# Gate, pool, conv-output and FFN projections moved to the row layout, with activations transposed back between stages

A Trainium2 kernel in Tile, reviewed for correctness before it was run.

## The reference

~~~python
import jax, jax.numpy as jnp
from jax import lax
import numpy as np
D_MODEL = 2048
BATCH = 1
SEQ = 256
DEPTH = 1
N_META = 16
POOL_WIDTH = D_MODEL
POOL_WINDOWS = (2, 4, 8, 16)
N_POOL_GROUPS = len(POOL_WINDOWS)
POOL_GROUP = POOL_WIDTH // N_POOL_GROUPS
CONV_WIDTH = D_MODEL
CONV_K = 3
N_BRANCHES = 2
FFN_HIDDEN = ((8 * D_MODEL // 3 + 255) // 256) * 256
IN_PROJ_WIDTH = POOL_WIDTH + 3 * CONV_WIDTH + N_BRANCHES * D_MODEL
EPS = 1e-6
kernel_name = "hybrid_pool_shortconv_gated_block"
def rms_norm(x, g):
    xf = x.astype(jnp.float32)
    y = xf * lax.rsqrt(jnp.mean(xf * xf, axis=-1, keepdims=True) + EPS)
    return (y * g.astype(jnp.float32)).astype(x.dtype)
def causal_multiscale_pool(u):
    b, l, _ = u.shape
    ug = u.reshape(b, l, N_POOL_GROUPS, POOL_GROUP).astype(jnp.float32)
    c = jnp.concatenate([jnp.zeros((b, 1, N_POOL_GROUPS, POOL_GROUP), jnp.float32),
                         jnp.cumsum(ug, axis=1)], axis=1)
    t1 = jnp.arange(1, l + 1, dtype=jnp.float32)
    outs = []
    for gi, w in enumerate(POOL_WINDOWS):
        cg = c[:, :, gi]
        c_lag = jnp.pad(cg, ((0, 0), (w - 1, 0), (0, 0)))[:, :l]
        win_sum = cg[:, 1:] - c_lag
        count = jnp.minimum(t1, jnp.float32(w))[None, :, None]
        outs.append(win_sum / count - ug[:, :, gi])
    return jnp.stack(outs, axis=2).astype(u.dtype)
def causal_depthwise_conv(v, w):
    l = v.shape[1]
    vp = jnp.pad(v, ((0, 0), (CONV_K - 1, 0), (0, 0)))
    return sum(w[k][None, None, :] * vp[:, k:k + l] for k in range(CONV_K))
def setup_inputs(seed: int = 0) -> dict:
    key = jax.random.key(seed)
    ks = jax.random.split(key, 16)
    f32 = jnp.float32
    nrm = lambda k, shape, scale: jax.random.normal(k, shape, f32) * scale
    return {
        "x": nrm(ks[0], (BATCH, SEQ, D_MODEL), 1.0),
        "meta_tokens": nrm(ks[1], (N_META, D_MODEL), 1.0),
        "norm_mix_g": 1.0 + nrm(ks[2], (D_MODEL,), 0.02),
        "w_in": nrm(ks[3], (D_MODEL, IN_PROJ_WIDTH), D_MODEL ** -0.5),
        "b_gate": nrm(ks[4], (N_BRANCHES * D_MODEL,), 0.02),
        "pool_w": nrm(ks[5], (N_POOL_GROUPS, POOL_GROUP, POOL_GROUP), POOL_GROUP ** -0.5),
        "pool_scale": 1.0 + nrm(ks[6], (POOL_WIDTH,), 0.02),
        "conv_w": nrm(ks[7], (CONV_K, CONV_WIDTH), CONV_K ** -0.5),
        "conv_out_w": nrm(ks[8], (CONV_WIDTH, D_MODEL), CONV_WIDTH ** -0.5),
        "w_o": nrm(ks[9], (D_MODEL, D_MODEL), D_MODEL ** -0.5),
        "norm_ffn_g": 1.0 + nrm(ks[10], (D_MODEL,), 0.02),
        "w_gate_up": nrm(ks[11], (D_MODEL, 2 * FFN_HIDDEN), D_MODEL ** -0.5),
        "w_down": nrm(ks[12], (FFN_HIDDEN, D_MODEL), FFN_HIDDEN ** -0.5),
        "norm_final_g": 1.0 + nrm(ks[13], (D_MODEL,), 0.02),
    }
def reference(x, meta_tokens, norm_mix_g, w_in, b_gate, pool_w, pool_scale, conv_w,
              conv_out_w, w_o, norm_ffn_g, w_gate_up, w_down, norm_final_g):
    b = x.shape[0]
    meta = jnp.broadcast_to(meta_tokens[None].astype(x.dtype), (b, N_META, D_MODEL))
    h = jnp.concatenate([meta, x], axis=1)
    splits = np.cumsum([POOL_WIDTH, CONV_WIDTH, CONV_WIDTH, CONV_WIDTH, D_MODEL]).tolist()
    for _ in range(DEPTH):
        hn = rms_norm(h, norm_mix_g)
        proj = hn @ w_in
        u, gb_in, gc_in, v_in, ga_lin, gbr_lin = jnp.split(proj, splits, axis=-1)
        pooled = causal_multiscale_pool(u)
        y_a = jnp.einsum("blgc,gcd->blgd", pooled, pool_w).reshape(b, -1, POOL_WIDTH)
        y_a = y_a * pool_scale
        y_b = (gb_in * causal_depthwise_conv(gc_in * v_in, conv_w)) @ conv_out_w
        gates = jax.nn.sigmoid(jnp.concatenate([ga_lin, gbr_lin], axis=-1) + b_gate)
        g_a, g_b = jnp.split(gates, 2, axis=-1)
        h = h + (g_a * y_a + g_b * y_b) @ w_o
        hn = rms_norm(h, norm_ffn_g)
        gate, up = jnp.split(hn @ w_gate_up, 2, axis=-1)
        h = h + (jax.nn.silu(gate) * up) @ w_down
    out = rms_norm(h, norm_final_g)
    return out[:, N_META:]
_drawn_inputs = setup_inputs
def setup_inputs(seed=0):
    import zlib
    import numpy as np
    out = dict(_drawn_inputs(seed))
    spreads = {}
    factors = {'norm_mix_g': 2.862,
     'b_gate': 8.0,
     'pool_scale': 26.689,
     'norm_ffn_g': 14.405,
     'norm_final_g': 7.683}
    for name, (base, spread) in spreads.items():
        noise = np.random.default_rng([zlib.crc32(name.encode()), seed]).standard_normal(out[name].shape)
        drawn = base * np.exp(spread * noise) if base else spread * noise
        out[name] = __import__('jax').numpy.asarray(drawn.astype(out[name].dtype))
    for name, factor in factors.items():
        out[name] = (out[name] * factor).astype(out[name].dtype)
    return out
~~~

## The kernel before

This version passed the check below.

~~~python
from contextlib import ExitStack
import concourse.bass as bass
import concourse.tile as tile
from concourse import mybir
from concourse._compat import with_exitstack
from concourse.masks import make_identity
F32 = mybir.dt.float32
F32R = mybir.dt.float32r
AF = mybir.ActivationFunctionType
ALU = mybir.AluOpType
PSUM = bass.MemoryType.PSUM
P = 128
D = 2048
KT = D // P
NMETA = 16
SEQ = 256
T = NMETA + SEQ
HALO = 2
NH = SEQ + HALO
WINDOWS = (2, 4, 8, 16)
GT = KT // len(WINDOWS)
FF = 5632
FT = FF // P
EPS = 1e-6
CH = 8
HEAD = CH // 2
LOADS_AHEAD = 4
SPLITS_AHEAD = 2
BW = 4
BC = BW * P
NC = D // BC
NB = SEQ // P
C_GMIX, C_BGATE, C_PSCALE, C_CONV, C_GFFN = 0, 16, 48, 64, 112
NCONST = 128
@with_exitstack
def block_kernel(ctx: ExitStack, tc: tile.TileContext, xT, xn, gfin, consts, weights, out):
    nc = tc.nc
    one = ctx.enter_context(tc.tile_pool(name="one", bufs=1))
    apool = ctx.enter_context(tc.tile_pool(name="apool", bufs=FT))
    wraw = ctx.enter_context(tc.tile_pool(name="wraw", bufs=5))
    whi = ctx.enter_context(tc.tile_pool(name="whi", bufs=3))
    wlo = ctx.enter_context(tc.tile_pool(name="wlo", bufs=3))
    tmp = ctx.enter_context(tc.tile_pool(name="tmp", bufs=1))
    ps = ctx.enter_context(tc.tile_pool(name="ps", bufs=8, space=PSUM))
    scope = ExitStack()
    spool = scope.enter_context(tc.tile_pool(name="spool", bufs=KT))
    xall = one.tile([P, KT, T], F32, name="xall", tag="stream")
    cst = one.tile([P, NCONST], F32, name="cst")
    ones = one.tile([P, P], F32, name="ones")
    ident = one.tile([P, P], F32, name="ident")
    nc.gpsimd.dma_start(out=cst, in_=consts)
    nc.vector.memset(ones, 1.0)
    def col(base, j):
        return cst[:, base + j : base + j + 1]
    def bank():
        return ps.tile([P, 512], F32, name="acc")
    def ring(name, n=SEQ):
        return tmp.tile([P, n], F32, name=name, tag="ring", bufs=10)
    def keep(name, slot):
        return tmp.tile([P, NH], F32, name=name, tag=f"keep{slot}")
    dummy = bank()
    for _ in range(WARM):
        nc.tensor.matmul(out=dummy[:, :P], lhsT=ones, rhs=ones, start=True, stop=True)
    make_identity(nc, ident)
    raws, splits = {}, {}
    n_chunks = weights.shape[0]
    def load(c, eng=None, parts=1):
        raw = wraw.tile([P, CH * P], F32, name="raw")
        step = CH * P // parts
        for s in range(0, CH * P, step):
            (eng or nc.sync).dma_start(out=raw[:, s : s + step], in_=weights[c, :, s : s + step])
        raws[c] = raw
    def split_weights(c, parts=1):
        raw = raws.pop(c)
        hi = whi.tile([P, CH * P], F32R, name="hi")
        lo = wlo.tile([P, CH * P], F32R, name="lo")
        step = CH * P // parts
        for s in range(0, CH * P, step):
            q = slice(s, s + step)
            nc.scalar.copy(out=hi[:, q], in_=raw[:, q])
            nc.vector.tensor_tensor(out=lo[:, q], in0=raw[:, q], in1=hi[:, q], op=ALU.subtract)
        splits[c] = hi, lo
    state = {"tile": 0, "loaded": 0, "split": 0}
    def advance(c):
        while state["loaded"] < min(c + LOADS_AHEAD + 1, n_chunks):
            load(state["loaded"])
            state["loaded"] += 1
        while state["split"] < min(c + SPLITS_AHEAD + 1, n_chunks):
            split_weights(state["split"])
            state["split"] += 1
    def next_tile():
        c, i = divmod(state["tile"], CH)
        if i == 0:
            advance(c)
            splits.pop(c - 1, None)
        state["tile"] += 1
        hi, lo = splits[c]
        return hi[:, i * P : (i + 1) * P], lo[:, i * P : (i + 1) * P]
    def next_block():
        c, i = divmod(state["tile"], CH)
        assert i % BW == 0
        if i == 0:
            advance(c)
            splits.pop(c - 1, None)
        state["tile"] += BW
        hi, lo = splits[c]
        return hi[:, i * P : (i + BW) * P], lo[:, i * P : (i + BW) * P]
    def mm_rows(p, a, b, block, first, last):
        hi, lo = block
        t = slice(b * P, (b + 1) * P)
        nc.tensor.matmul(out=p, lhsT=a[:, 0, t], rhs=hi, start=first, stop=False)
        nc.tensor.matmul(out=p, lhsT=a[:, 0, t], rhs=lo, start=False, stop=False)
        nc.tensor.matmul(out=p, lhsT=a[:, 1, t], rhs=hi, start=False, stop=last)
    def rows(acts, held=0):
        ps_ = [bank() for _ in range(NB)]
        n = len(acts)
        for k in range(n - held):
            blk = next_block()
            for b in range(NB):
                mm_rows(ps_[b], acts[k], b, blk, k == 0, k == n - 1)
        kept = []
        for k in range(n - held, n):
            kept.append(next_block())
            mm_rows(ps_[0], acts[k], 0, kept[-1], k == 0, k == n - 1)
        for k, blk in zip(range(n - held, n), kept):
            mm_rows(ps_[1], acts[k], 1, blk, k == 0, k == n - 1)
        return ps_
    def mm_pair(p, a, off, first, last):
        hi, lo = next_tile()
        nc.tensor.matmul(out=p, lhsT=hi, rhs=a[:, :, off : off + SEQ], start=first, stop=False)
        nc.tensor.matmul(out=p[:, :SEQ], lhsT=lo, rhs=a[:, 0, off : off + SEQ], start=False, stop=last)
    def mm_flat(p, a, off, n, first, last):
        hi, lo = next_tile()
        p = p[:, :n]
        nc.tensor.matmul(out=p, lhsT=hi, rhs=a[:, 0, off : off + n], start=first, stop=False)
        nc.tensor.matmul(out=p, lhsT=hi, rhs=a[:, 1, off : off + n], start=False, stop=False)
        nc.tensor.matmul(out=p, lhsT=lo, rhs=a[:, 0, off : off + n], start=False, stop=last)
    def pair(rhs, off=0):
        p = bank()
        for i, a in enumerate(rhs):
            mm_pair(p, a, off, i == 0, i == len(rhs) - 1)
        return p
    def flat(rhs, off, n):
        p = bank()
        for i, a in enumerate(rhs):
            mm_flat(p, a, off, n, i == 0, i == len(rhs) - 1)
        return p
    def join(p):
        b = ring("b")
        nc.scalar.copy(out=b, in_=p[:, SEQ : 2 * SEQ])
        t = ring("t")
        nc.vector.tensor_tensor(out=t, in0=p[:, :SEQ], in1=b, op=ALU.add)
        return t
    def binary(o, a, b, op=ALU.mult):
        nc.vector.tensor_tensor(out=o, in0=a, in1=b, op=op)
        return o
    def split(dst, src, scale=None):
        n = src.shape[-1]
        hi, lo = dst[:, 0, :n], dst[:, 1, :n]
        if scale is None:
            nc.scalar.copy(out=hi, in_=src)
            nc.vector.tensor_tensor(out=lo, in0=src, in1=hi, op=ALU.subtract)
        else:
            nc.scalar.activation(out=hi, in_=src, func=AF.Copy, scale=scale)
            nc.vector.scalar_tensor_tensor(out=lo, in0=src, scalar=scale, in1=hi, op0=ALU.mult, op1=ALU.subtract)
        return dst
    def wide(src, scale):
        return split(spool.tile([P, 2, T], F32R, name="xp"), src, scale)
    def narrow(src):
        return split(apool.tile([P, 2, SEQ], F32R, name="act"), src)
    def add_square(acc, src, first):
        if first:
            nc.scalar.activation(out=acc, in_=src, func=AF.Square)
            return
        sq = ring("sq", src.shape[-1])
        nc.scalar.activation(out=sq, in_=src, func=AF.Square)
        binary(acc, acc, sq, ALU.add)
    def rsqrt(r, ms, sd, y, y2, m2):
        nc.scalar.activation(out=sd, in_=ms, func=AF.Sqrt)
        nc.vector.reciprocal(out=y, in_=sd)
        nc.vector.tensor_tensor(out=y2, in0=y, in1=y, op=ALU.mult)
        nc.vector.scalar_tensor_tensor(out=m2, in0=ms, scalar=-0.5, in1=y2, op0=ALU.mult, op1=ALU.mult)
        nc.vector.scalar_tensor_tensor(out=r, in0=m2, scalar=1.5, in1=y, op0=ALU.add, op1=ALU.mult)
    def mean(o, p):
        nc.vector.tensor_scalar(out=o, in0=p, scalar1=1.0 / D, scalar2=EPS, op0=ALU.mult, op1=ALU.add)
    def rstd(acc, n, name):
        tot = bank()
        nc.tensor.matmul(out=tot[:, :n], lhsT=ones, rhs=acc, start=True, stop=True)
        ms = ring("ms", n)
        mean(ms, tot[:, :n])
        r = one.tile([P, n], F32, name=name)
        rsqrt(r, ms, ring("sd", n), ring("y", n), ring("y2", n), ring("m2", n))
        return r
    def square_sum(n, name):
        return one.tile([P, n], F32, name=name, tag="ssq")
    xsp = []
    heads = [bank() for _ in range(HEAD)]
    w0 = WINDOWS[0]
    for c in range(KT * HEAD // CH):
        k0 = c * CH // HEAD
        k1 = k0 + CH // HEAD
        parts = 2 if c == 0 else 1
        if c == 0:
            for k in range(k0, k1):
                nc.sync.dma_start(out=xall[:, k : k + 1, :], in_=xT[:, k : k + 1, :])
        else:
            nc.sync.dma_start(out=xall[:, k0:k1, :], in_=xT[:, k0:k1, :])
        load(c, nc.scalar if c == 0 else None, parts)
        state["loaded"] = c + 1
    for c in range(KT * HEAD // CH):
        k0 = c * CH // HEAD
        k1 = k0 + CH // HEAD
        xsp += [wide(xall[:, k, :], col(C_GMIX, k)) for k in range(k0, k1)]
        split_weights(c, 2 if c == 0 else 1)
        state["split"] = c + 1
        for k in range(k0, k1):
            for m in range(HEAD):
                cc, i = divmod(state["tile"], CH)
                state["tile"] += 1
                hi, lo = splits[cc]
                hi, lo = hi[:, i * P : (i + 1) * P], lo[:, i * P : (i + 1) * P]
                p, a, f, last = heads[m][:, : SEQ + w0], xsp[k], NMETA - w0, k == KT - 1
                nc.tensor.matmul(out=p, lhsT=hi, rhs=a[:, 0, f:], start=k == 0, stop=False)
                nc.tensor.matmul(out=p, lhsT=hi, rhs=a[:, 1, f:], start=False, stop=False)
                nc.tensor.matmul(out=p, lhsT=lo, rhs=a[:, 0, f:], start=False, stop=last)
    acc1 = square_sum(T, "acc1")
    for k in range(KT):
        add_square(acc1, xall[:, k, :], k == 0)
    pooled = []
    def pool(j, p, r):
        w = WINDOWS[j // GT]
        n = SEQ + w
        u = binary(ring("u", n), p[:, :n], r[:, T - n :])
        s, lo, d = u, 0, 1
        while d < w:
            nxt = ring("win", n)
            nc.vector.tensor_tensor(out=nxt[:, lo + d :], in0=s[:, lo + d :], in1=s[:, lo : n - d], op=ALU.add)
            s, lo, d = nxt, lo + d, 2 * d
        pl = ring("pl")
        nc.vector.scalar_tensor_tensor(out=pl, in0=s[:, w:], scalar=1.0 / w, in1=u[:, w:],
                                       op0=ALU.mult, op1=ALU.subtract)
        pooled.append(narrow(pl))
    w = WINDOWS[HEAD // GT]
    p = flat(xsp, NMETA - w, SEQ + w)
    r1 = rstd(acc1, T, "r1")
    for j in range(HEAD):
        pool(j, heads[j], r1)
    pool(HEAD, p, r1)
    for j in range(HEAD + 1, KT):
        w = WINDOWS[j // GT]
        pool(j, flat(xsp, NMETA - w, SEQ + w), r1)
    rh, rs = r1[:, T - NH :], r1[:, NMETA:]
    zs = []
    for j in range(KT):
        gc = binary(keep("gc", 0), flat(xsp, NMETA - HALO, NH)[:, :NH], rh)
        v = binary(ring("v", NH), flat(xsp, NMETA - HALO, NH)[:, :NH], rh)
        q = binary(ring("q", NH), gc, v)
        y = ring("c0")
        nc.scalar.activation(out=y, in_=q[:, :SEQ], func=AF.Copy, scale=col(C_CONV, j))
        for i in (1, 2):
            o = ring("c1") if i == 1 else keep("cv", 1)[:, :SEQ]
            nc.vector.scalar_tensor_tensor(out=o, in0=q[:, i : i + SEQ], scalar=col(C_CONV + i * KT, j), in1=y,
                                           op0=ALU.mult, op1=ALU.add)
            y = o
        g = binary(ring("g"), join(pair(xsp, NMETA)), rs)
        zs.append(narrow(binary(ring("z"), g, y)))
    ss = []
    def gate(slot, base, j):
        t = binary(ring("gl"), join(pair(xsp, NMETA)), rs)
        g = keep("gate", slot)[:, :SEQ]
        nc.scalar.activation(out=g, in_=t, func=AF.Sigmoid, bias=col(base, j))
        return g
    for j in range(KT):
        ga = gate(0, C_BGATE, j)
        gb = gate(1, C_BGATE + KT, j)
        g0 = j // GT * GT
        t = join(pair(pooled[g0 : g0 + GT]))
        ya = keep("ya", 2)[:, :SEQ]
        nc.vector.scalar_tensor_tensor(out=ya, in0=t, scalar=col(C_PSCALE, j), in1=ga, op0=ALU.mult, op1=ALU.mult)
        yb = binary(ring("yb"), join(pair(zs)), gb)
        ss.append(narrow(binary(ring("s"), yb, ya, ALU.add)))
    hn = one.tile([P, NB, D], F32, name="hn", tag="stream")
    nc.gpsimd.dma_start(out=hn, in_=xn)
    acc2 = square_sum(SEQ, "acc2")
    hsp = []
    def turn(c):
        for j in range(c * BW, (c + 1) * BW, 2):
            p = bank()
            for i in range(2):
                for b in range(NB):
                    q = i * SEQ + b * P
                    nc.tensor.transpose(out=p[:, q : q + P], in_=hn[:, b, (j + i) * P : (j + i + 1) * P], identity=ident)
            for i in range(2):
                ht = p[:, i * SEQ : (i + 1) * SEQ]
                hsp.append(wide(ht, col(C_GFFN, j + i)))
                add_square(acc2, ht, j + i == 0)
    for c in range(NC):
        for b, p in enumerate(rows(ss)):
            h = hn[:, b, c * BC : (c + 1) * BC]
            binary(h, p, h, ALU.add)
        if c > 0:
            turn(c - 1)
    acts, r2 = [], None
    for j in range(FT):
        if j == 0:
            p = bank()
            for i in range(KT):
                if i == KT - BW:
                    turn(NC - 1)
                mm_pair(p, hsp[i], 0, i == 0, i == KT - 1)
        else:
            p = pair(hsp)
        if r2 is None:
            r2 = rstd(acc2, SEQ, "r2")
        g = binary(ring("gt"), join(p), r2)
        sg = ring("sg")
        nc.scalar.activation(out=sg, in_=g, func=AF.Sigmoid)
        gs = binary(keep("gs", 0)[:, :SEQ], g, sg)
        u = binary(ring("up"), join(pair(hsp)), r2)
        acts.append(narrow(binary(ring("a"), u, gs)))
    scope.close()
    fin = ctx.enter_context(tc.tile_pool(name="fin", bufs=1))
    gf = fin.tile([P, D], F32, name="gf")
    nc.gpsimd.dma_start(out=gf, in_=gfin)
    hg = fin.tile([P, NB, D], F32, name="hg")
    junk = fin.tile([P, BC], F32, name="junk")
    part = fin.tile([P, NB, NC], F32, name="part")
    base = fin.tile([P, NB], F32, name="base")
    st = fin.tile([P, NB, 6], F32, name="st")
    preload = fin.tile([P, 1], F32, name="preload")
    for c in range(NC):
        q = slice(c * BC, (c + 1) * BC)
        last = c == NC - 1
        for b, p in enumerate(rows(acts, HELD if last else 0)):
            h = hn[:, b, q]
            binary(h, p, h, ALU.add)
            nc.scalar.activation(out=junk, in_=h, func=AF.Square, accum_out=part[:, b, c : c + 1])
            (nc.vector if last else nc.gpsimd).tensor_tensor(out=hg[:, b, q], in0=h, in1=gf[:, q], op=ALU.mult)
            if c == 0 and b == 1:
                nc.scalar.activation(out=preload, in_=ones[:, 0:1], func=AF.Sqrt)
            if c == NC - 2:
                s = base[:, b : b + 1]
                binary(s, part[:, b, 0:1], part[:, b, 1:2], ALU.add)
                binary(s, s, part[:, b, 2:3], ALU.add)
                mean(s, s)
            if last:
                ms, sd, y, y2, m2, r = [st[:, b, i : i + 1] for i in range(6)]
                nc.vector.scalar_tensor_tensor(out=ms, in0=part[:, b, c : c + 1], scalar=1.0 / D, in1=base[:, b : b + 1],
                                               op0=ALU.mult, op1=ALU.add)
                rsqrt(r, ms, sd, y, y2, m2)
                o, half = hg[:, b, :], D // 2
                nc.vector.tensor_scalar(out=o[:, :half], in0=o[:, :half], scalar1=r, scalar2=None, op0=ALU.mult)
                nc.sync.dma_start(out=out[b * P : (b + 1) * P, :half], in_=o[:, :half])
                nc.scalar.activation(out=o[:, half:], in_=o[:, half:], func=AF.Copy, scale=r)
                nc.scalar.dma_start(out=out[b * P : (b + 1) * P, half:], in_=o[:, half:])
HELD = 6
WARM = 14
def tiles_of(w):
    import numpy as np
    k, m = w.shape
    return np.asarray(w).reshape(k // P, P, m // P, P).transpose(2, 0, 1, 3)
def by_rows(t):
    m, k = t.shape[:2]
    return t.reshape(m // BW, BW, k, P, P).transpose(0, 2, 1, 3, 4)
def stream_of(w_in, pool_w, conv_out_w, w_o, w_gate_up, w_down):
    import numpy as np
    wi = tiles_of(w_in)
    wp = np.concatenate([tiles_of(g) for g in np.asarray(pool_w)])
    wc, wo, wg, wd = (tiles_of(w) for w in (conv_out_w, w_o, w_gate_up, w_down))
    rows = [wi[:HEAD].transpose(1, 0, 2, 3)] + [wi[j] for j in range(HEAD, KT)]
    for j in range(KT):
        rows += [wi[2 * KT + j], wi[3 * KT + j], wi[KT + j]]
    for j in range(KT):
        rows += [wi[4 * KT + j], wi[5 * KT + j], wp[j], wc[j]]
    rows += [by_rows(wo)]
    for j in range(FT):
        rows += [wg[j], wg[FT + j]]
    rows += [by_rows(wd)]
    total = sum(r.size for r in rows) // (P * P)
    out = np.empty((total // CH, P, CH, P), wi.dtype)
    flat, i = out.transpose(0, 2, 1, 3), 0
    for r in rows:
        for t in r.reshape(-1, P, P):
            flat[i // CH, i % CH] = t
            i += 1
    return out.reshape(total // CH, P, CH * P)
def kernel(x, meta_tokens, norm_mix_g, w_in, b_gate, pool_w, pool_scale, conv_w, conv_out_w, w_o,
           norm_ffn_g, w_gate_up, w_down, norm_final_g):
    import numpy as np
    import concourse.bacc as bacc
    from concourse.bass_utils import run_bass_kernel_spmd
    def cols(v):
        return np.asarray(v).reshape(-1, P).T
    seq = np.concatenate([np.asarray(meta_tokens), np.asarray(x)[0]], axis=0)
    arrays = {
        "xT": np.ascontiguousarray(seq.reshape(T, KT, P).transpose(2, 1, 0)),
        "xn": np.ascontiguousarray(np.asarray(x)[0].reshape(NB, P, D).transpose(1, 0, 2)),
        "gfin": np.ascontiguousarray(np.broadcast_to(np.asarray(norm_final_g), (P, D))),
        "consts": np.ascontiguousarray(np.concatenate(
            [cols(v) for v in (norm_mix_g, b_gate, pool_scale, conv_w, norm_ffn_g)], axis=1)),
        "weights": stream_of(w_in, pool_w, conv_out_w, w_o, w_gate_up, w_down),
    }
    nc = bacc.Bacc("TRN2", target_bir_lowering=False, num_devices=1)
    args = [nc.dram_tensor(n, v.shape, mybir.dt.from_np(v.dtype), kind="ExternalInput").ap()
            for n, v in arrays.items()]
    args.append(nc.dram_tensor("out", (SEQ, D), F32, kind="ExternalOutput").ap())
    with tile.TileContext(nc) as tc:
        block_kernel(tc, *args)
    r = run_bass_kernel_spmd(nc, [arrays], core_ids=[0])
    return r.results[0]["out"].reshape(1, SEQ, D)
~~~

## The change

The change makes the gate, pool, conv-output, gate and up projections use the activation as the stationary operand and 512 weight columns as the moving operand, as the output projections already did. Results then have tokens on partitions, so both RMS scales become per-partition scalars, and gate bias and pool scale arrive as a broadcast `spread` array. `turn` transposes each 512-column block back on TensorE before the next contraction. One 44-slot activation pool is shared by tag among `pooled`, `zs`, `ss`, the gate rows and the FFN activations, and the early scratch pool is closed to make room for the row scratch.

~~~diff
--- before.py
+++ after.py
@@ -29,22 +29,24 @@
 BW = 4
 BC = BW * P
 NC = D // BC
 NB = SEQ // P
-C_GMIX, C_BGATE, C_PSCALE, C_CONV, C_GFFN = 0, 16, 48, 64, 112
-NCONST = 128
+FC = FF // BC
+C_GMIX, C_CONV, C_GFFN = 0, 16, 64
+NCONST = 80
 @with_exitstack
-def block_kernel(ctx: ExitStack, tc: tile.TileContext, xT, xn, gfin, consts, weights, out):
+def block_kernel(ctx: ExitStack, tc: tile.TileContext, xT, xn, gfin, consts, spread, weights, out):
     nc = tc.nc
     one = ctx.enter_context(tc.tile_pool(name="one", bufs=1))
-    apool = ctx.enter_context(tc.tile_pool(name="apool", bufs=FT))
+    apool = ctx.enter_context(tc.tile_pool(name="apool", bufs=1))
     wraw = ctx.enter_context(tc.tile_pool(name="wraw", bufs=5))
     whi = ctx.enter_context(tc.tile_pool(name="whi", bufs=3))
     wlo = ctx.enter_context(tc.tile_pool(name="wlo", bufs=3))
-    tmp = ctx.enter_context(tc.tile_pool(name="tmp", bufs=1))
     ps = ctx.enter_context(tc.tile_pool(name="ps", bufs=8, space=PSUM))
     scope = ExitStack()
     spool = scope.enter_context(tc.tile_pool(name="spool", bufs=KT))
+    early = ExitStack()
+    tmp = early.enter_context(tc.tile_pool(name="tmp", bufs=1))
     xall = one.tile([P, KT, T], F32, name="xall", tag="stream")
     cst = one.tile([P, NCONST], F32, name="cst")
     ones = one.tile([P, P], F32, name="ones")
     ident = one.tile([P, P], F32, name="ident")
@@ -106,16 +108,18 @@
         hi, lo = splits[c]
         return hi[:, i * P : (i + BW) * P], lo[:, i * P : (i + BW) * P]
     def mm_rows(p, a, b, block, first, last):
         hi, lo = block
-        t = slice(b * P, (b + 1) * P)
+        t = slice(a.shape[-1] - SEQ + b * P, a.shape[-1] - SEQ + (b + 1) * P)
         nc.tensor.matmul(out=p, lhsT=a[:, 0, t], rhs=hi, start=first, stop=False)
         nc.tensor.matmul(out=p, lhsT=a[:, 0, t], rhs=lo, start=False, stop=False)
         nc.tensor.matmul(out=p, lhsT=a[:, 1, t], rhs=hi, start=False, stop=last)
-    def rows(acts, held=0):
+    def rows(acts, held=0, n=None, before=None):
         ps_ = [bank() for _ in range(NB)]
-        n = len(acts)
+        n = n or len(acts)
         for k in range(n - held):
+            if before and k == n - BW:
+                before()
             blk = next_block()
             for b in range(NB):
                 mm_rows(ps_[b], acts[k], b, blk, k == 0, k == n - 1)
         kept = []
@@ -165,10 +169,23 @@
             nc.vector.scalar_tensor_tensor(out=lo, in0=src, scalar=scale, in1=hi, op0=ALU.mult, op1=ALU.subtract)
         return dst
     def wide(src, scale):
         return split(spool.tile([P, 2, T], F32R, name="xp"), src, scale)
-    def narrow(src):
-        return split(apool.tile([P, 2, SEQ], F32R, name="act"), src)
+    slots = {"a": 20, "b": 16, "x": 8}
+    def slot(tag, shape, dt=F32):
+        return apool.tile(shape, dt, name="act", tag=tag, bufs=slots[tag])
+    def narrow(src, tag):
+        return split(slot(tag, [P, 2, SEQ], F32R), src)
+    def turn(src, c, make):
+        for j in range(0, BW, 2):
+            p = bank()
+            for i in range(2):
+                for b in range(NB):
+                    q = i * SEQ + b * P
+                    f = slice((j + i) * P, (j + i + 1) * P)
+                    nc.tensor.transpose(out=p[:, q : q + P], in_=src[b][:, f], identity=ident)
+            for i in range(2):
+                make(c * BW + j + i, p[:, i * SEQ : (i + 1) * SEQ])
     def add_square(acc, src, first):
         if first:
             nc.scalar.activation(out=acc, in_=src, func=AF.Square)
             return
@@ -238,9 +255,9 @@
             s, lo, d = nxt, lo + d, 2 * d
         pl = ring("pl")
         nc.vector.scalar_tensor_tensor(out=pl, in0=s[:, w:], scalar=1.0 / w, in1=u[:, w:],
                                        op0=ALU.mult, op1=ALU.subtract)
-        pooled.append(narrow(pl))
+        pooled.append(narrow(pl, "a"))
     w = WINDOWS[HEAD // GT]
     p = flat(xsp, NMETA - w, SEQ + w)
     r1 = rstd(acc1, T, "r1")
     for j in range(HEAD):
@@ -262,63 +279,86 @@
             nc.vector.scalar_tensor_tensor(out=o, in0=q[:, i : i + SEQ], scalar=col(C_CONV + i * KT, j), in1=y,
                                            op0=ALU.mult, op1=ALU.add)
             y = o
         g = binary(ring("g"), join(pair(xsp, NMETA)), rs)
-        zs.append(narrow(binary(ring("z"), g, y)))
-    ss = []
-    def gate(slot, base, j):
-        t = binary(ring("gl"), join(pair(xsp, NMETA)), rs)
-        g = keep("gate", slot)[:, :SEQ]
-        nc.scalar.activation(out=g, in_=t, func=AF.Sigmoid, bias=col(base, j))
-        return g
-    for j in range(KT):
-        ga = gate(0, C_BGATE, j)
-        gb = gate(1, C_BGATE + KT, j)
-        g0 = j // GT * GT
-        t = join(pair(pooled[g0 : g0 + GT]))
-        ya = keep("ya", 2)[:, :SEQ]
-        nc.vector.scalar_tensor_tensor(out=ya, in0=t, scalar=col(C_PSCALE, j), in1=ga, op0=ALU.mult, op1=ALU.mult)
-        yb = binary(ring("yb"), join(pair(zs)), gb)
-        ss.append(narrow(binary(ring("s"), yb, ya, ALU.add)))
+        zs.append(narrow(binary(ring("z"), g, y), "b"))
+    r1p = one.tile([P, NB], F32, name="r1p")
+    p = bank()
+    for b in range(NB):
+        t = slice(NMETA + b * P, NMETA + (b + 1) * P)
+        nc.tensor.transpose(out=p[:, b * P : (b + 1) * P], in_=r1[:, t], identity=ident)
+    for b in range(NB):
+        nc.vector.tensor_copy(out=r1p[:, b : b + 1], in_=p[:, b * P : b * P + 1])
+    early.close()
+    tmr = scope.enter_context(tc.tile_pool(name="tmr", bufs=1))
+    ss, s_rows = [], {}
+    def turn_s(c):
+        turn(s_rows.pop(c), c, lambda j, p: ss.append(narrow(p, "a")))
+    def gates(bias):
+        gs = []
+        for b, p in enumerate(rows(xsp)):
+            g = slot("x", [P, BC])
+            nc.vector.scalar_tensor_tensor(out=g, in0=p, scalar=r1p[:, b : b + 1], in1=bias, op0=ALU.mult, op1=ALU.add)
+            nc.scalar.activation(out=g, in_=g, func=AF.Sigmoid)
+            gs.append(g)
+        return gs
+    for c in range(NC):
+        sp = tmr.tile([P, 3, BC], F32, name="sp", tag="sp", bufs=2)
+        nc.gpsimd.dma_start(out=sp, in_=spread[:, :, c * BC : (c + 1) * BC])
+        ga = gates(sp[:, 0, :])
+        for g in ga:
+            binary(g, g, sp[:, 2, :])
+        if c > 0:
+            turn_s(c - 1)
+        gb = gates(sp[:, 1, :])
+        for b, p in enumerate(rows(pooled[c * GT : (c + 1) * GT])):
+            binary(ga[b], p, ga[b])
+        for b, p in enumerate(rows(zs)):
+            binary(gb[b], p, gb[b])
+            binary(gb[b], gb[b], ga[b], ALU.add)
+        s_rows[c] = gb
     hn = one.tile([P, NB, D], F32, name="hn", tag="stream")
     nc.gpsimd.dma_start(out=hn, in_=xn)
-    acc2 = square_sum(SEQ, "acc2")
+    sq2 = one.tile([P, NB, NC], F32, name="sq2")
+    r2 = one.tile([P, NB], F32, name="r2")
     hsp = []
-    def turn(c):
-        for j in range(c * BW, (c + 1) * BW, 2):
-            p = bank()
-            for i in range(2):
-                for b in range(NB):
-                    q = i * SEQ + b * P
-                    nc.tensor.transpose(out=p[:, q : q + P], in_=hn[:, b, (j + i) * P : (j + i + 1) * P], identity=ident)
-            for i in range(2):
-                ht = p[:, i * SEQ : (i + 1) * SEQ]
-                hsp.append(wide(ht, col(C_GFFN, j + i)))
-                add_square(acc2, ht, j + i == 0)
+    def turn_h(c):
+        turn([hn[:, b, c * BC : (c + 1) * BC] for b in range(NB)], c,
+             lambda j, p: hsp.append(wide(p, col(C_GFFN, j))))
     for c in range(NC):
-        for b, p in enumerate(rows(ss)):
+        for b, p in enumerate(rows(ss, n=KT, before=(lambda: turn_s(NC - 1)) if c == 0 else None)):
             h = hn[:, b, c * BC : (c + 1) * BC]
             binary(h, p, h, ALU.add)
+            junk = tmr.tile([P, BC], F32, name="junk", tag="row", bufs=4)
+            nc.scalar.activation(out=junk, in_=h, func=AF.Square, accum_out=sq2[:, b, c : c + 1])
         if c > 0:
-            turn(c - 1)
-    acts, r2 = [], None
-    for j in range(FT):
-        if j == 0:
-            p = bank()
-            for i in range(KT):
-                if i == KT - BW:
-                    turn(NC - 1)
-                mm_pair(p, hsp[i], 0, i == 0, i == KT - 1)
-        else:
-            p = pair(hsp)
-        if r2 is None:
-            r2 = rstd(acc2, SEQ, "r2")
-        g = binary(ring("gt"), join(p), r2)
-        sg = ring("sg")
-        nc.scalar.activation(out=sg, in_=g, func=AF.Sigmoid)
-        gs = binary(keep("gs", 0)[:, :SEQ], g, sg)
-        u = binary(ring("up"), join(pair(hsp)), r2)
-        acts.append(narrow(binary(ring("a"), u, gs)))
+            turn_h(c - 1)
+    st2 = one.tile([P, NB, 6], F32, name="st2")
+    for b in range(NB):
+        ms, sd, y, y2, m2 = [st2[:, b, i : i + 1] for i in range(5)]
+        binary(ms, sq2[:, b, 0:1], sq2[:, b, 1:2], ALU.add)
+        binary(ms, ms, sq2[:, b, 2:3], ALU.add)
+        binary(ms, ms, sq2[:, b, 3:4], ALU.add)
+        mean(ms, ms)
+        rsqrt(r2[:, b : b + 1], ms, sd, y, y2, m2)
+    acts, a_rows = [], {}
+    def turn_a(c):
+        order = [t for t in slots for _ in range(slots[t])]
+        turn(a_rows.pop(c), c, lambda j, p: acts.append(narrow(p, order[j])))
+    for c in range(FC):
+        gs = []
+        for b, p in enumerate(rows(hsp, n=KT, before=(lambda: turn_h(NC - 1)) if c == 0 else None)):
+            r = r2[:, b : b + 1]
+            g = tmr.tile([P, BC], F32, name="gs", tag="row", bufs=4)
+            nc.scalar.activation(out=g, in_=p, func=AF.Sigmoid, scale=r)
+            nc.vector.scalar_tensor_tensor(out=g, in0=p, scalar=r, in1=g, op0=ALU.mult, op1=ALU.mult)
+            gs.append(g)
+        if c > 0:
+            turn_a(c - 1)
+        for b, p in enumerate(rows(hsp)):
+            nc.vector.scalar_tensor_tensor(out=gs[b], in0=p, scalar=r2[:, b : b + 1], in1=gs[b], op0=ALU.mult, op1=ALU.mult)
+        a_rows[c] = gs
+    first = rows(acts, n=FT, before=lambda: turn_a(FC - 1))
     scope.close()
     fin = ctx.enter_context(tc.tile_pool(name="fin", bufs=1))
     gf = fin.tile([P, D], F32, name="gf")
     nc.gpsimd.dma_start(out=gf, in_=gfin)
@@ -330,9 +370,9 @@
     preload = fin.tile([P, 1], F32, name="preload")
     for c in range(NC):
         q = slice(c * BC, (c + 1) * BC)
         last = c == NC - 1
-        for b, p in enumerate(rows(acts, HELD if last else 0)):
+        for b, p in enumerate(first if c == 0 else rows(acts, HELD if last else 0)):
             h = hn[:, b, q]
             binary(h, p, h, ALU.add)
             nc.scalar.activation(out=junk, in_=h, func=AF.Square, accum_out=part[:, b, c : c + 1])
             (nc.vector if last else nc.gpsimd).tensor_tensor(out=hg[:, b, q], in0=h, in1=gf[:, q], op=ALU.mult)
@@ -369,13 +409,15 @@
     wc, wo, wg, wd = (tiles_of(w) for w in (conv_out_w, w_o, w_gate_up, w_down))
     rows = [wi[:HEAD].transpose(1, 0, 2, 3)] + [wi[j] for j in range(HEAD, KT)]
     for j in range(KT):
         rows += [wi[2 * KT + j], wi[3 * KT + j], wi[KT + j]]
-    for j in range(KT):
-        rows += [wi[4 * KT + j], wi[5 * KT + j], wp[j], wc[j]]
+    for c in range(NC):
+        j, k = c * BW, (c + 1) * BW
+        rows += [by_rows(w[j:k]) for w in (wi[4 * KT : 5 * KT], wi[5 * KT :], wp, wc)]
     rows += [by_rows(wo)]
-    for j in range(FT):
-        rows += [wg[j], wg[FT + j]]
+    for c in range(FC):
+        j, k = c * BW, (c + 1) * BW
+        rows += [by_rows(wg[j:k]), by_rows(wg[FT + j : FT + k])]
     rows += [by_rows(wd)]
     total = sum(r.size for r in rows) // (P * P)
     out = np.empty((total // CH, P, CH, P), wi.dtype)
     flat, i = out.transpose(0, 2, 1, 3), 0
@@ -396,9 +438,11 @@
         "xT": np.ascontiguousarray(seq.reshape(T, KT, P).transpose(2, 1, 0)),
         "xn": np.ascontiguousarray(np.asarray(x)[0].reshape(NB, P, D).transpose(1, 0, 2)),
         "gfin": np.ascontiguousarray(np.broadcast_to(np.asarray(norm_final_g), (P, D))),
         "consts": np.ascontiguousarray(np.concatenate(
-            [cols(v) for v in (norm_mix_g, b_gate, pool_scale, conv_w, norm_ffn_g)], axis=1)),
+            [cols(v) for v in (norm_mix_g, conv_w, norm_ffn_g)], axis=1)),
+        "spread": np.ascontiguousarray(np.broadcast_to(
+            np.concatenate([np.asarray(b_gate), np.asarray(pool_scale)]).reshape(1, 3, D), (P, 3, D))),
         "weights": stream_of(w_in, pool_w, conv_out_w, w_o, w_gate_up, w_down),
     }
     nc = bacc.Bacc("TRN2", target_bir_lowering=False, num_devices=1)
     args = [nc.dram_tensor(n, v.shape, mybir.dt.from_np(v.dtype), kind="ExternalInput").ap()
~~~

## The check

The check is the build for the chip, then a run in the instruction-level simulator with its race detector on. The run must end, and the outputs must be finite and agree with the reference within bounds. The ways it can end:

A. it passes
B. a data race: two accesses to the same memory (SBUF, PSUM or DRAM) that nothing orders, a PSUM bank conflict among them
C. a semaphore race: a wait that different increments can meet, or an increment or clear that is not ordered with a wait and can change what the wait sees
D. deadlock or hang: instructions wait on each other for ever, whether the build finds the cycle, the simulator stops, or the run times out
E. NaN or inf turns up in an output or on the way
F. wrong values: finite, but they differ from the reference by more than the check allows
G. a read of memory that was never written or still holds another tile's data, or an access out of bounds
H. the build refuses the kernel: no space, an operand or instruction that the hardware rules do not allow, or a check of the builder such as low-precision accumulation
I. the chip stops the program with an error

## The review, before the run

**Weight stream.** Head, pool and conv phases consume 64 + 192 + 768 = 1024 tiles, exactly 128 chunks, so `assert i % BW == 0` holds. Each gate trip consumes 64 + 64 + 16 + 64 tiles in the order `ga`, `gb`, `wp`, `wc`, matching `stream_of`. Each FFN trip consumes 64 + 64, gate then up. The final `HELD = 6` blocks still cover three chunks. Safe.

**Slots in `apool`.**
- Tag "a" has 20: 16 `pooled`, then `ss[0:4]` in the spare four. `ss[4:8]` replaces `pooled[0:4]`, last read in trip 0, and so on. No wait points forward.
- Tag "x" has 8, and each trip takes four. The tiles reused in trip 2 are finished by `turn_s(0)` in trip 1.
- `acts` reuses all 44 after `ss`, `zs` and the gates are dead. `row` has four buffers for two trips of two `gs` tiles. Safe.

**PSUM.** `rows` holds two banks and `turn` adds two, against eight. Each accumulation group owns a bank, and transposes go to their own banks. Safe.

**Late blocks.** `before` runs at `k == n - BW`: 12 with 12 of 16 entries present, or 40 with 40 of 44. The lists are extended in time. Safe.

**Space.** `one` is about 21.1 KB, `apool` 90,112, the weight pools 45,056, `spool` 34,816 and `tmr` 20,480 bytes per partition. The sum is about 211,550. The Trainium skill's SBUF page gives about 208 KiB usable, or 212,992. Tight, but it fits. `tmp` is closed before `tmr` opens, and nothing later calls `ring` or `keep`.

**Scales and constants.** `r1` is equal on all partitions, so column 0 of its transpose gives one value per token. `spread` rows are the two bias halves and the pool scale. `C_CONV` and `C_GFFN` match the 80 columns. The `sq2` sum and `rsqrt` are consistent.

**Activation columns in `mm_rows`: least trust.** The slice is now `a.shape[-1] - SEQ + b * P`, which infers the token offset from tile width. There are three kinds of operand:
- `xsp` is `[P, 2, 272]` with all 272 columns written. Offset 16 skips the meta tokens. Correct.
- `pooled`, `zs`, `ss` and `acts` are `[P, 2, 256]`. Offset 0. Correct.
- `hsp` comes from `wide(p, col(C_GFFN, j))`, which allocates `spool.tile([P, 2, T], F32R, name="xp")`, also 272 wide. Its source is `p[:, i * SEQ : (i + 1) * SEQ]`, 256 wide. `split` sets `n = src.shape[-1]` and writes only `dst[:, 0, :n]` and `dst[:, 1, :n]`, columns 0 to 255, then returns the whole tile.

For `hsp`, `mm_rows` therefore computes 272 − 256 = 16. Block 0 reads columns 16 to 143 and block 1 reads 144 to 271. Columns 256 to 271 were never written in that tile. `spool` has 16 slots, all first filled by `xsp` across 272 columns, so those bytes still hold the earlier tile's data.

The old FFN used `mm_pair(p, hsp[i], 0, ...)` with explicit offset 0, so the same tile shape was harmless there. No line fills the tail or narrows the tile.

The first hit is `rows(hsp, n=KT, before=...)` at `c = 0`, `k = 0`, `b = 1`: `lhsT=a[:, 0, t]` with `t = 144:272`. The simulator refuses a read of bytes owned by an earlier tile. Without that refusal, every FFN row would be shifted by 16 tokens and the last 16 would be garbage. The earlier phases offer no failure that would come first, apart from the narrow space margin.

Chances: A 2%, B 1%, C 0.5%, D 2%, E 3%, F 6%, G 82%, H 3%, I 0.5%.

Forecast: G.

## The result

The version read memory that it had not written, or went out of bounds.

~~~text
RuntimeError: Attempt to read data for sbuf tensor xp_6852 (id: 1108) accessed memory that's potentially conflicting with
  - xp_134 (line 172, id: 18)
~~~

## The repair

A later version passed the same check. Against the failing version:

~~~diff
--- before.py
+++ after.py
@@ -167,7 +167,7 @@
         else:
             nc.scalar.activation(out=hi, in_=src, func=AF.Copy, scale=scale)
             nc.vector.scalar_tensor_tensor(out=lo, in0=src, scalar=scale, in1=hi, op0=ALU.mult, op1=ALU.subtract)
-        return dst
+        return dst[:, :, :n]
     def wide(src, scale):
         return split(spool.tile([P, 2, T], F32R, name="xp"), src, scale)
     slots = {"a": 20, "b": 16, "x": 8}
~~~

## Why

The change made `mm_rows` find the token columns from the width of whatever it is handed: `t = slice(a.shape[-1] - SEQ + b * P, a.shape[-1] - SEQ + (b + 1) * P)`. That is right for two kinds of operand. `xsp` entries are 272 columns wide and fully written, so the offset 16 skips the meta tokens. `pooled`, `zs`, `ss` and `acts` entries are 256 wide, so the offset is 0.

`hsp` is a third kind. Its entries come from `wide`, which allocates `spool.tile([P, 2, T], F32R, name="xp")`, 272 columns. The source is a 256-column PSUM slice, `p[:, i * SEQ : (i + 1) * SEQ]`. `split` takes `n = src.shape[-1]`, writes `dst[:, 0, :n]` and `dst[:, 1, :n]`, and then returns the whole `dst`. So the data sits in columns 0 to 255, while the shape says 272.

In `rows(hsp, ...)` the offset is therefore 272 − 256 = 16. Block 0 reads columns 16 to 143, which are written but belong to the wrong tokens. Block 1 reads 144 to 271, and columns 256 to 271 were never written in this tile. `spool` has `bufs=KT`, 16 slots, all used first by the 16 `xsp` tiles, so those bytes still belong to an `xp` tile of the first generation.

The message fits: a read for `xp_6852` meets bytes of `xp_134`, created at line 172. By the repair's hunk numbering, line 172 is the `spool.tile` line in `wide`. Before the change the FFN read `hsp` through `mm_pair(p, hsp[i], 0, ...)`, columns 0 to 255, so the unwritten tail did no harm.

The repair is one line: `return dst[:, :, :n]`. An `hsp` entry now reports a width of 256, the offset becomes 0, and the blocks read 0 to 127 and 128 to 255. For `xsp`, `n` is 272 and for `narrow` it is 256, the full tile in both cases, so no other operand changes.

This is a cure, because it removes the shift by 16 tokens as well as the stale read. Filling columns 256 to 271 would only have quieted the refusal and left the shift (not run). The repair touches nothing else, and the repaired version passed the same check, so the rest of the rewrite needed no change to pass.

The evidence does not settle which `hsp` entry `xp_6852` is, nor which matmul made the refused read. By code order the first candidate is `k == 0`, `b == 1` of the first FFN gate projection, but the message names no instruction.

## On a chip

By the code it would do harm on a chip too (not run): the matmuls would take FFN rows 0 to 239 from tokens 16 places later, scaled by the `r2` of the unshifted token. Rows 240 to 255 would come from whatever the slots last held in those columns, by the slot count the old `xsp` values. No skill page describes hardware tracking of which tile owns SBUF bytes, so nothing shown suggests that the chip would report it.

## The review in hindsight

The review was right in cause and letter. The deciding step was to list the kinds of operand that reach `mm_rows` and work out the offset for each, instead of checking the formula only against `xsp` and the `narrow` tiles.

It then set the allocated width in `wide` (272) against the written width in `split` (`n`, 256), and got 144 to 271 for block 1. Counting `spool`'s 16 slots against the 16 `xsp` tiles showed whose bytes lay in the tail, and the message names exactly such an earlier `xp` tile.

One detail goes further than the run shows. The review names the first refused matmul (`c = 0`, `k = 0`, `b = 1`), and the message names no matmul, so that remains a reading of code order.

## What to carry to other kernels

When a helper starts to derive an offset from an operand's shape, list every producer that feeds it and compare the allocated width with the width actually written. Here the partly filled tile did no harm while its readers gave explicit offsets that stayed inside the written columns, and it became a fault once a reader trusted its shape. Returning a view of just the written part keeps shape and contents in agreement; filling the unwritten tail here would leave the offset wrong.
